# A change to a kernel

A Trainium2 kernel in Tile. Each change is traced through the code before it is run; then its result is given, and at the end why.

## The inputs

From the reference program:

~~~python
D_MODEL = 1024
BATCH = 1
SEQ = 512
DEPTH = 2
A_HEADS = 8
A_HEAD_DIM = 64
A_WIDTH = A_HEADS * A_HEAD_DIM
A_DECAY_LORA = 64
A_ICLR_LORA = 64
A_GATE_LORA = 128
A_GN_EPS = 64e-5
A_SIZES = (A_WIDTH, A_WIDTH, A_WIDTH, A_DECAY_LORA, A_ICLR_LORA, A_GATE_LORA)
A_COLS = sum(A_SIZES)
B_HEADS = 4
B_KEY_DIM = 64
B_VAL_DIM = 128
B_KEY_WIDTH = B_HEADS * B_KEY_DIM
B_VAL_WIDTH = B_HEADS * B_VAL_DIM
B_GATE_LORA = 16
B_GATE_TAU = 16.0
B_CHUNK = 64
B_NORM_EPS = 1e-5
B_SIZES = (B_KEY_WIDTH, B_KEY_WIDTH, B_VAL_WIDTH, B_VAL_WIDTH, B_GATE_LORA)
B_COLS = sum(B_SIZES)
EVEN_COLS = A_COLS + B_COLS
EVEN_OUT = A_WIDTH + B_VAL_WIDTH
C_HEADS = 8
C_HEAD_DIM = 128
C_WIDTH = C_HEADS * C_HEAD_DIM
C_IDX_HEADS = 4
C_IDX_DIM = 64
C_INDEX_TOPK = 256
C_QBLOCK = 128
C_SIZES = (C_WIDTH, C_HEAD_DIM, C_HEAD_DIM, C_IDX_HEADS * C_IDX_DIM, C_IDX_DIM, C_IDX_HEADS)
ODD_COLS = sum(C_SIZES)
ROPE_THETA = 10000.0
N_EXPERTS = 16
N_GROUPS = 4
TOP_K = 2
D_EXPERT = 256
LN_EPS = 1e-5
~~~

The reference program's inputs, by name, type and shape:

~~~text
x: float32 [1, 512, 1024]
w_in_even: float32 [1, 1024, 3344]
a_mu: float32 [1, 1792]
a_w0: float32 [1, 512]
a_w2: float32 [1, 64, 512]
a_a0: float32 [1, 512]
a_a2: float32 [1, 64, 512]
a_g2: float32 [1, 128, 512]
a_kk_scale: float32 [1, 512]
a_ka_scale: float32 [1, 512]
a_r_k: float32 [1, 8, 64]
a_gn_g: float32 [1, 512]
a_gn_b: float32 [1, 512]
b_gate_w2: float32 [1, 16, 256]
b_gate_b: float32 [1, 256]
b_norm_g: float32 [1, 512]
w_out_even: float32 [1, 1024, 1024]
w_in_odd: float32 [1, 1024, 1604]
c_ik_ln_g: float32 [1, 64]
c_ik_ln_b: float32 [1, 64]
w_out_odd: float32 [1, 1024, 1024]
ln1_g: float32 [2, 1024]
ln1_b: float32 [2, 1024]
ln2_g: float32 [2, 1024]
ln2_b: float32 [2, 1024]
router_w: float32 [1024, 16]
router_bias: float32 [16]
exp_w_gate: float32 [2, 16, 1024, 256]
exp_w_up: float32 [2, 16, 1024, 256]
exp_w_down: float32 [2, 16, 256, 1024]
~~~

## The kernel

This version passes the check below. Parts that the changes do not touch are left out, as marked.

~~~python
import math
from contextlib import ExitStack
import numpy as np
import concourse.bass as bass
import concourse.tile as tile
from concourse import mybir
from concourse._compat import with_exitstack
F32 = mybir.dt.float32
F32R = mybir.dt.float32r
I32 = mybir.dt.int32
BF16 = mybir.dt.bfloat16
AF = mybir.ActivationFunctionType
ALU = mybir.AluOpType
AX = mybir.AxisListType
PSUM = bass.MemoryType.PSUM
DRAM = bass.MemoryType.DRAM
P = 128
T = 512
# ... lines 19 to 29 stand in the diff
LN_EPS = 1e-5
PC_MU, PC_W0, PC_A0, PC_KK, PC_KA, PC_RK, PC_GNG, PC_GNB, PC_GB, PC_NG = 0, 14, 18, 22, 26, 30, 34, 38, 42, 44
NPRM = 48
# ... lines 33 to 38 left out
def split_hi_lo(nc, hi, lo, src):
    return (nc.scalar.copy(hi, src),
            nc.vector.tensor_tensor(lo, src, hi.bitcast(F32), op=ALU.subtract))
# ... lines 42 to 44 left out
    nc.tensor.matmul(out, al, bh, start=False, stop=stop)
def layer0_mixers(tc, k, I, dbg):
    nc = tc.nc
# ... lines 48 to 55 stand in the diff
        NV1, NV2, NSM, NSV, NCH = 13, 4, 3, 2, 1
        prm = cst.tile([P, NPRM], F32, name="prm")
        nc.sync.dma_start(prm, I["prm"])
# ... lines 59 to 62 left out
        xh = xp.tile([P, KC, T], F32R, name="xh", tag="xh")
        xl = xp.tile([P, KC, T], F32R, name="xl", tag="xl")
        first = k.w.get(I["w0"][0], cut=2)
        for c in range(KC):
            xr = vp.tile([P, T], F32, name="xr", tag="v", bufs=NV1)
            nc.sync.dma_start(xr, I["xT"][c * P:(c + 1) * P, :])
            split_hi_lo(nc, xh[:, c], xl[:, c], xr)
        def proj_cm(blk, ncol=P):
            wh, wl = (z[:, 0:KC * ncol].rearrange("p (k c) -> p k c", k=KC)
                      for z in (k.w.get(I["w0x"] if ncol < P else I["w0"][blk], KC * ncol) if blk else first))
            o = ps.tile([P, T], F32, name="pj", tag="pj", bufs=2)
            for c in range(KC):
                mm3(nc, o[:ncol], wh[:, c, :ncol], wl[:, c, :ncol], xh[:, c], xl[:, c], c == 0, c == KC - 1)
            return o
        def shifted(blk, dst):
            o = proj_cm(blk)
            tmp = pm.tile([P, T + 1], F32, name="shtmp", tag="shtmp")
            nc.gpsimd.memset(tmp[:, 0:1], 0.0)
            nc.scalar.activation(tmp[:, 1:T + 1], o, AF.Copy, scale=col(PC_MU, blk))
            nc.vector.scalar_tensor_tensor(dst, o, mcol(PC_MU, blk), tmp[:, 0:T], op0=ALU.mult, op1=ALU.add)
        xwa = pm.tile([P, T], F32, name="xwa", tag="xwa", bufs=1)
        shifted(0, xwa)
        xg = pm.tile([P, T], F32, name="xg", tag="xg", bufs=1)
        shifted(1, xg)
        if dbg:
            dbg("pm_xwa", xwa); dbg("pm_xg", xg)
# ... lines 89 to 96 left out
        rst = cload("c_rst", [P, T])
# ... lines 98 to 105 left out
        nc.scalar.activation(xg, xg, AF.Sigmoid)
        V = lambda name: vp.tile([P, T], F32, name=name, tag="v", bufs=NV1)
        V2 = lambda name: v2p.tile([P, T], F32, name=name, tag="v2", bufs=NV2)
        SM = lambda name, shape=(P, T): ps.tile(list(shape), F32, name=name, tag="sm", bufs=NSM)
        SV = lambda name, shape=(P, T): ps.tile(list(shape), F32, name=name, tag="sv", bufs=NSV)
        tt, stt, ts = nc.vector.tensor_tensor, nc.vector.scalar_tensor_tensor, nc.vector.tensor_scalar
# ... lines 112 to 118 left out
        def spread(small, n, V=V, SM=SM, eng=nc.gpsimd):
            w = V("sprd").rearrange("p (i e d) -> p i e d", i=NT, e=n)
            eng.tensor_copy(w, small.unsqueeze(3).to_broadcast([P, NT, n, P // n]))
            o = SM("sp")
            for i in range(NT):
# ... lines 124 to 129 stand in the diff
            nc.scalar.activation(sg, zp, AF.Sigmoid, bias=col(PC_W0, p))
            ap_ = SM("ap")
            mm(ap_, wa2[64:128, p * P:(p + 1) * P], xwa[64:128], start=True, stop=True)
# ... lines 133 to 148 left out
            pp = rp.tile([P, 8, 65], F32, name="pp", tag="pp")
# ... lines 150 to 156 left out
            ar = rp.tile([P, NT, 2, P], F32, name="ar", tag="ar")
# ... lines 158 to 184 left out
            AQ = rp.tile([P, 8, 256], F32, name="AQ", tag="AQ")
            R = rp.tile([P, NT, 2, P], F32, name="R", tag="R")
            TK = rp.tile([P, NT, 3, P], F32, name="TK", tag="TK")
# ... lines 188 to 242 left out
        def rwkv_solve(d):
            p, AQ, R, TK, xbd, ar, pp, yks, bon = (d[n] for n in ("p", "AQ", "R", "TK", "xbd", "ar", "pp", "yks", "bon"))
            U = sp.tile([P, NT, 2, P], F32, name="U", tag="U")
            for e in range(2):
# ... lines 247 to 259 left out
                z2 = SV("z2", (P, NT, P))
# ... lines 261 to 298 left out
            yp = SV("yp")
# ... lines 300 to 396 left out
        def gla_out():
# ... lines 398 to 404 left out
            for h in range(4):
# ... lines 406 to 413 left out
                if dbg:
                    dbg(f"yb{h}", k.y[:, 4 + h])
        st = [None] * 4
        for tok in L0_ORDER.split():
            if tok[0] == "p":
                st[int(tok[1])] = rwkv_pair(int(tok[1]))
            elif tok[0] == "s":
                rwkv_solve(st[int(tok[1])])
            elif tok[0] == "h":
                gla_heads(int(tok[1]))
            elif tok == "v":
                gla_v()
            elif tok == "c":
                k.constants(V)
            elif tok == "w":
                es2.close()
# ... lines 430 to 432 left out
def behind(tc, a, b, wait=False):
    c, r = mybir.DependencyClass, mybir.DependencyReason
    info = mybir.DependencyInfo(c.Sync, r.DATA) if wait else mybir.DependencyInfo(c.NoSync, r.DATA)
# ... lines 436 to 454 stand in the diff
            if self.flight and len(self.loads) >= self.flight:
                behind(self.tc, ld, self.loads[-self.flight], wait=True)
            self.loads.append(ld)
# ... lines 458 to 464 stand in the diff
    v = pool.tile(shape, F32, name=tag + "v", tag=tag + "v")
    nc.vector.tensor_scalar(v, src, scale, eps, op0=ALU.mult, op1=ALU.add)
# ... lines 467 to 479 left out
    for hf in range(2):
# ... lines 481 to 490 left out
def ln_root(nc, sm, mv, v, y, _=None):
# ... lines 492 to 496 left out
def out_proj_ln(tc, k, L, sm, hp, proj, g, b, order):
    nc = tc.nc
    gw, gs, bw = k.gw[L]
    stt = nc.vector.scalar_tensor_tensor
    B, R, HT, LG = {}, {}, {}, {}
# ... lines 502 to 506 left out
    def turn(i, hf):
        if hf == 0:
            HT[i] = hp.tile([P, KC, P], F32, name="hT", tag="hT")
        tp = k.ps.tile([P, 4, P], F32, name="htp", tag="sm", bufs=3)
        for c in range(4):
            cc = hf * 4 + c
            nc.tensor.transpose(tp[:, c], k.h[:, i, cc * P:(cc + 1) * P], k.ident)
        k.turned = nc.scalar.copy(HT[i][:, hf * 4:hf * 4 + 4], tp)
# ... lines 515 to 520 left out
        R[i] = ln_root(nc, sm, *m)
# ... lines 522 to 524 left out
        k.late = [nc.scalar.activation(t, k.eps, AF.Sigmoid)]
# ... lines 526 to 541 left out
    def rest():
# ... lines 543 to 555 left out
        def late():
# ... lines 557 to 559 left out
    before = None
    for i, hf in order:
# ... lines 562 to 587 left out
    for L in range(2):
# ... lines 589 to 597 left out
def route(nc, k, rp, sm, hp, lg, rest, dbg=None):
    tt, stt, ts = nc.vector.tensor_tensor, nc.vector.scalar_tensor_tensor, nc.vector.tensor_scalar
    R = lambda name, *sh, dt=F32: sm.tile([P] + list(sh), dt, name=name, bufs=1)
    K = lambda name, *sh, dt=F32: k.rp.tile([P] + list(sh), dt, name=name, tag=name)
# ... lines 602 to 607 left out
    pr = R("rpr", 16, 6)
# ... lines 609 to 611 left out
    gs = R("rgs", NT, 4)
    nc.vector.tensor_reduce(gs.rearrange("p i g -> p (i g)"), pr, axis=AX.X, op=ALU.max)
    gm, ing = R("rgm", NT, 1), R("ring", NT, 4)
    nc.vector.tensor_reduce(gm, gs, axis=AX.X, op=ALU.max)
    tt(ing, gs, gm.to_broadcast([P, NT, 4]), op=ALU.is_equal)
    tt(ing, ing, k.desc[:, None, 12:16].to_broadcast([P, NT, 4]), op=ALU.mult)
    nc.vector.tensor_reduce(gm, ing, axis=AX.X, op=ALU.max)
    tt(ing, ing, gm.to_broadcast([P, NT, 4]), op=ALU.not_equal)
    selm = R("rselm", NT, 16)
# ... lines 621 to 623 left out
    m8, r2, r1 = R("rm8", NT, 8), R("rr2", NT, 16), R("rr1", NT, 16)
# ... lines 625 to 629 left out
    M = R("rM", NT, 16, dt=BF16)
    ts(M, r2, BIG, None, op0=ALU.is_equal)
    cum = k.ps.tile([P, NT + 1, 16], F32, name="cum", tag="ch", bufs=1)
    for i in range(NT + 1):
        for j in range(min(i + 1, NT)):
            nc.tensor.matmul(cum[:, i], k.tri if j == i else k.ones, M[:, j], start=j == 0, stop=j == min(i, NT - 1))
# ... lines 636 to 639 left out
    OH = R("roh", 2, NT, 16)
    ts(OH[:, 0], r1, BIG, None, op0=ALU.is_equal)
    stt(OH[:, 1], r2, BIG, OH[:, 0], op0=ALU.is_equal, op1=ALU.subtract)
    L = K("rL", 2, NT, 3, 16, dt=F32R)
    tt(L[:, :, :, 0], OH, k.tok1.unsqueeze(3).to_broadcast([P, 2, NT, 16]), op=ALU.mult)
# ... lines 645 to 651 stand in the diff
    def lists(a, b):
        for n in range(8):
            nc.tensor.matmul(lst[:, a:b].rearrange("p a e -> p (a e)"), E[:, n // NT, n % NT],
                             L[:, n // NT, n % NT, a:b].rearrange("p a e -> p (a e)"), start=n == 0, stop=n == 7)
    lists(0, 1)
    tgt = K("rtgt", 16, dt=I32)
    ts(tgt, lst[:, 0], 1024.0, None, op0=ALU.add)
    gv, den, gf = R("rgv", 2, NT, 1), R("rden", NT, 1), R("rgf", 2, NT, 16)
    tt(tmp, s[:, None].to_broadcast([P, 2, NT, 16]), OH, op=ALU.mult)
    nc.vector.tensor_reduce(gv, tmp, axis=AX.X, op=ALU.add)
    tt(den, gv[:, 0], gv[:, 1], op=ALU.add)
    ts(den, den, ALPHA, None, op0=ALU.mult)
# ... lines 664 to 666 left out
    nc.scalar.copy(L[:, :, :, 1], gf)
    tt(L[:, :, :, 2], gf, L[:, :, :, 1].bitcast(F32), op=ALU.subtract)
    lists(1, 3)
    dl = K("rdl", NT, 2)
    for i in range(NT):
        ts(dl[:, i], lst[:, 0, 14:16], 1024.0 - P * i, None, op0=ALU.add)
    gate = K("rgate", 16)
    nc.scalar.copy(gate, lst[:, 1])
    tt(gate, gate, lst[:, 2], op=ALU.add)
    cnt = K("rcnt", 16)
    nc.vector.tensor_copy(cnt, cum[:, NT])
    mxc = R("rmxc", 1)
    nc.vector.tensor_reduce(mxc, cnt, axis=AX.X, op=ALU.max)
    ovf = K("rovf", 1, dt=I32)
    k.late.append(ts(ovf, mxc, 128.0, None, op0=ALU.is_gt))
    k.route = (rk, L, cnt, ovf, tgt, gate, dl)
    if dbg:
        dbg("r_gate", gate)
def overflow_lists(nc, k, rp):
    tt, stt, ts = nc.vector.tensor_tensor, nc.vector.scalar_tensor_tensor, nc.vector.tensor_scalar
    rk, Lr, cnt = k.route[:3]
    R = lambda name, *sh, dt=F32: rp.tile([P] + list(sh), dt, name=name)
    LB = R("oLB", 2, 3, 16)
    fl = R("ofl", 3, 16)
    for b in range(3):
        lst = k.ps.tile([P, 3, 16], F32, name="olst", tag="sm", bufs=3)
        n_ = 0
        for q in range(2):
            for i in range(NT):
                d = rp.tile([P, 1], F32, name="od", tag="od", bufs=2)
                ts(d, rk[:, q, i], -128.0 * (b + 1), None, op0=ALU.add)
                e_ = rp.tile([P, P], F32R, name="re", tag="re", bufs=2)
                ts(e_, k.iota, d, None, op0=ALU.is_equal)
# ... lines 700 to 704 left out
        ts(fl[:, b], cnt, 128.0 * (b + 1), None, op0=ALU.is_gt)
    f48 = fl.rearrange("p b e -> p (b e)")
    zero, inc, oh = R("ozero", 48), R("oinc", 48), R("ooh", 48)
    nc.vector.memset(zero, 0.0)
    nc.vector.tensor_tensor_scan(inc, f48, zero, 0.0, op0=ALU.add, op1=ALU.add)
    ecol = R("oecol", 3, 16)
    ts(ecol, k.desc[:, None, :].to_broadcast([P, 3, 16]), -1.0, 16.0, op0=ALU.mult, op1=ALU.add)
    tmp = R("otmp", 48)
    V = R("oV", 3, 7)
    srcs = [LB[:, 0].rearrange("p b e -> p (b e)"), LB[:, 1].rearrange("p b e -> p (b e)"), ecol.rearrange("p b e -> p (b e)")]
    for n in range(7):
        stt(oh, inc, float(n + 1), f48, op0=ALU.is_equal, op1=ALU.mult)
        for j, v in enumerate(srcs):
            tt(tmp, v, oh, op=ALU.mult)
            nc.vector.tensor_reduce(V[:, j, n:n + 1], tmp, axis=AX.X, op=ALU.add)
    tgt, ex = R("otgt", 7, dt=I32), R("oex", 7, dt=I32)
    ts(tgt, V[:, 0], 1024.0, None, op0=ALU.add)
    nc.vector.tensor_copy(ex, V[:, 2])
    return tgt, V[:, 1], ex
def overflow_block(nc, k, I, L, xp, hp, yp, xg, tgt, gate, ex, n):
    tt, stt = nc.vector.tensor_tensor, nc.vector.scalar_tensor_tensor
    e = nc.sync.value_load(ex[0:1, n:n + 1], min_val=0, max_val=15)
    nc.gpsimd.indirect_dma_start(out=xg, out_offset=None, in_=k.hD,
                                 in_offset=bass.IndirectOffsetOnAxis(ap=tgt[:, n:n + 1], axis=0),
                                 bounds_check=T - 1, oob_is_err=False)
    xT = xp.tile([P, KC, P], F32, name="oxT", tag="xgh")
    for hf in range(2):
        tp = k.ps.tile([P, 4, P], F32, name="oxtp", tag="sm", bufs=3)
        for c in range(4):
            cc = hf * 4 + c
            nc.tensor.transpose(tp[:, c], xg[:, cc * P:(cc + 1) * P], k.ident)
        nc.scalar.copy(xT[:, hf * 4:hf * 4 + 4], tp)
    gu = k.ps.tile([P, 512], F32, name="ogu", tag="pj", bufs=2)
    for j in range(4):
        w = xp.tile([P, 1024], F32, name="ow", tag="xgl")
        nc.sync.dma_start(w, I["wgu"][L, bass.ds(e, 1), :, j * 1024:(j + 1) * 1024].rearrange("o p c -> (o p) c"))
        for c2 in range(2):
            c = 2 * j + c2
            nc.tensor.matmul(gu, xT[:, c], w[:, c2 * 512:c2 * 512 + 512], start=c == 0, stop=c == KC - 1)
    sg = hp.tile([P, 256], F32, name="osg", tag="sg")
    nc.scalar.activation(sg, gu[:, 0:256], AF.Sigmoid)
    tt(sg, gu[:, 0:256], sg, op=ALU.mult)
    hh = hp.tile([P, 256], F32, name="ohh", tag="ohh", bufs=1)
    stt(hh, sg, gate[:, n:n + 1], gu[:, 256:512], op0=ALU.mult, op1=ALU.mult)
    tp = k.ps.tile([P, 2, P], F32, name="ohtp", tag="sm", bufs=3)
    for f in range(2):
        nc.tensor.transpose(tp[:, f], hh[:, f * P:(f + 1) * P], k.ident)
    ht = hp.tile([P, 2, P], F32, name="oht", tag="hth")
    nc.scalar.copy(ht, tp)
    wd = []
    for f in range(2):
        w = xp.tile([P, 1024], F32, name="ow", tag="xgl")
        nc.sync.dma_start(w, I["wdn"][L, bass.ds(e, 1), f].rearrange("o p c -> (o p) c"))
        wd.append(w)
    ys = yp.tile([P, D], F32, name="oys", tag="ys")
    for hf in range(2):
        cs = slice(hf * 512, hf * 512 + 512)
        yo = k.ps.tile([P, 512], F32, name="oyo", tag="sv", bufs=2)
        for f in range(2):
            nc.tensor.matmul(yo, ht[:, f], wd[f][:, cs], start=f == 0, stop=f == 1)
        nc.scalar.copy(ys[:, cs], yo)
    nc.gpsimd.indirect_dma_start(out=k.Y, out_offset=bass.IndirectOffsetOnAxis(ap=tgt[:, n:n + 1], axis=0),
                                 in_=ys, in_offset=None, bounds_check=T - 1, oob_is_err=False, compute_op=ALU.add)
def moe_ln(tc, k, I, L, w, xgp, xgs, tail, dbg):
    nc = tc.nc
    tt, stt = nc.vector.tensor_tensor, nc.vector.scalar_tensor_tensor
    with ExitStack() as es:
        pool = lambda name, bufs=1, **kw: es.enter_context(tc.tile_pool(name=f"{name}{L}", bufs=bufs, reuse_waits="tile", **kw))
        yp, rp, hp, xp = pool("my", 2), pool("mr"), pool("mh", 2), pool("mx", 2)
        tgt, gate, dl = k.route[4:]
        X, H = {}, {}
        def gather(e):
            xg = xgs[e % 3]
            nc.gpsimd.indirect_dma_start(out=xg, out_offset=None, in_=k.hD,
                                         in_offset=bass.IndirectOffsetOnAxis(ap=tgt[:, e:e + 1], axis=0),
                                         bounds_check=T - 1, oob_is_err=False)
            xh = xp.tile([P, KC, P], F32R, name="xgh", tag="xgh")
            xl = xp.tile([P, KC, P], F32R, name="xgl", tag="xgl")
            for hf in range(2):
                tp = k.ps.tile([P, 4, P], F32, name="xtp", tag="sm", bufs=3)
                for c in range(4):
                    cc = hf * 4 + c
# ... lines 787 to 799 stand in the diff
                    mm3(nc, gu, xh[:, c], xl[:, c], wh[:, cs], wl[:, cs], c == 0, c == KC - 1)
            sg = hp.tile([P, 256], F32, name="sg", tag="sg")
            nc.scalar.activation(sg, gu[:, 0:256], AF.Sigmoid)
            tt(sg, gu[:, 0:256], sg, op=ALU.mult)
            hh = hp.tile([P, 256], F32, name="hh", tag="hh")
            stt(hh, sg, gate[:, e:e + 1], gu[:, 256:512], op0=ALU.mult, op1=ALU.mult)
            H[e] = hh
        def hid_t(e):
            hh = H.pop(e)
# ... lines 809 to 811 left out
            hth = hp.tile([P, 2, P], F32R, name="hth", tag="hth")
            htl = hp.tile([P, 2, P], F32R, name="htl", tag="htl")
            split_hi_lo(nc, hth, htl, tp)
            H[e] = hth, htl
        def down(e):
# ... lines 817 to 823 stand in the diff
                cs = slice(hf * 512, hf * 512 + 512)
                yo = k.ps.tile([P, 512], F32, name="yo", tag="sv", bufs=2)
                for f in range(2):
                    mm3(nc, yo, hth[:, f], htl[:, f], wd[f][0][:, cs], wd[f][1][:, cs], f == 0, f == 1)
                if e >= 14:
                    split_hi_lo(nc, ys[0][:, cs], ys[1][:, cs], yo)
                else:
                    nc.scalar.copy(ys[:, cs], yo)
            if e >= 14:
                Y.append(ys)
                return
            nc.gpsimd.indirect_dma_start(out=k.Y, out_offset=bass.IndirectOffsetOnAxis(ap=tgt[:, e:e + 1], axis=0),
                                         in_=ys, in_offset=None, bounds_check=T - 1, oob_is_err=False, compute_op=ALU.add)
        Y = []
        def further():
            ov = nc.values_load(k.route[3][0:1, 0:1], min_val=0, max_val=1)
            with tc.If(ov > 0):
# ... lines 841 to 865 stand in the diff
        Z = [zp.tile([P, D], F32, name="z", tag="tl") for _ in range(NT)]
        for i in range(NT):
            ld = nc.sync.dma_start(Z[i], k.Y[i * P:(i + 1) * P, :])
        g, b = xgs[1], xgs[2]
        for v, n in ((g, "ln2g"), (b, "ln2b")):
            k.last_load = nc.sync.dma_start(v, I[n][L:L + 1, :].partition_broadcast(P))
            behind(tc, k.last_load, ld)
        S, X, ZP = {}, {}, {}
        def total(i):
            ZP[i] = [k.ps.tile([P, 512], F32, name="zt", tag=("pj", "sv")[i % 2], bufs=2) for _ in range(2)]
            for hf, zp_ in enumerate(ZP[i]):
                cs = slice(hf * 512, hf * 512 + 512)
                nc.tensor.matmul(zp_, k.ident, Z[i][:, cs], start=True, stop=False)
                for o, y in zip(onehot, Y):
# ... lines 880 to 891 left out
        def finish(i):
            X[i] = k.h[:, i] if L == 0 else Z[i]
            stt(X[i], Z[i], S[i][1], b, op0=ALU.mult, op1=ALU.add)
# ... lines 895 to 900 left out
        def gain(i):
            stt(Z[i], Z[i], -0.5, g, op0=ALU.mult, op1=ALU.mult)
            X[i] = k.h[:, i] if L == 0 else Z[i]
            nc.gpsimd.tensor_tensor(X[i], Z[i], b, op=ALU.add)
        for i in range(NT):
            total(i)
        step = {"s": stats, "c": centre, "r": root, "f": finish, "n": norm, "g": gain, "d": lambda i: done(i, X[i])}
        with tc.manual_schedule(engines={mybir.EngineType.DVE}):
            for tok in TAIL[L].split():
                step[tok[0]](int(tok[1]))
def bvec(nc, pool, src, name, n=D):
    t = pool.tile([P, n], F32, name=name)
    nc.sync.dma_start(t, src.partition_broadcast(P))
# ... lines 914 to 920 stand in the diff
        for hf in range(2):
            tp = k.ps.tile([P, 4, P], F32, name="x1tp", tag="sm", bufs=3)
# ... lines 923 to 929 stand in the diff
def dsa(tc, k, I, es, weights, xt, dbg):
    nc = tc.nc
    tt, stt, ts = nc.vector.tensor_tensor, nc.vector.scalar_tensor_tensor, nc.vector.tensor_scalar
    mm = nc.tensor.matmul
    ps = k.ps
    SM = lambda name, shape=(P, 512): ps.tile(list(shape), F32, name=name, tag="sm", bufs=3)
# ... lines 936 to 943 stand in the diff
    ikT = cst.tile([P, T], F32, name="ikT")
    iw = cst.tile([P, NT, 4], F32, name="iw")
    def chunks(name, grp, ncol, lo=None):
        n = 1024 // ncol
        n0 = len(w.loads)
        cw = [w.get(I[name][grp, :, j * n * ncol:min(KC, (j + 1) * n) * ncol], min(KC - j * n, n) * ncol, lo)
              for j in range((KC + n - 1) // n)]
# ... lines 951 to 957 stand in the diff
    ikg, ikb = bvec(nc, cst, I["ikg"], "ikg", 64), bvec(nc, cst, I["ikb"], "ikb", 64)
    def rope(dst, src, tab, nh, hd):
        h2 = hd // 2
        cosb = tab[:, 0:1].unsqueeze(1).to_broadcast([P, nh, 2, h2])
# ... lines 962 to 973 stand in the diff
        for c in range(KC):
            wh, wl = wch(c)
            mm3(nc, o[:, 0:ncol], xh[:, c], xl[:, c], wh, wl, c == 0, c == KC - 1)
        return o
    oik = cst.tile([P, NT, 68], F32, name="oik")
    def kvi(i, wch):
        tsl = slice(i * P, (i + 1) * P)
        o = proj(i, wch, 324)
        kr = wk.tile([P, 1, P], F32, name="kr", tag="kr")
        rope(kr, o[:, 0:128].unsqueeze(1), rq[:, i], 1, 128)
        nc.scalar.copy(vt[:, i], o[:, 128:256])
        nc.scalar.copy(oik[:, i], o[:, 256:324])
        tp = SM("tpk", (P, P))
        nc.tensor.transpose(tp, kr[:, 0], k.ident)
        nc.scalar.copy(kT[:, tsl], tp)
    def iq(i, wch):
        tsl = slice(i * P, (i + 1) * P)
        o = proj(i, wch, 256)
        iqr = wk.tile([P, 4, 64], F32, name="iqr", tag="iqr")
        rope(iqr, o[:, 0:256].rearrange("p (h d) -> p h d", h=4), ri[:, i], 4, 64)
        tp = SM("tpi", (P, 2, P))
        for q in range(2):
            nc.tensor.transpose(tp[:, q], iqr[:, 2 * q:2 * q + 2].rearrange("p h d -> p (h d)"), k.ident)
        nc.scalar.copy(iqT[:, :, tsl], tp)
    def ik():
        o = oik
        ts(iw, o[:, :, 64:68], 1.0 / 16.0, None, op0=ALU.mult)
# ... lines 1001 to 1008 left out
        z = wk.tile([P, NT, 64], F32, name="ikz", tag="iqr")
        tt(z, o[:, :, 0:64], bc(mv[:, :, 0:1]), op=ALU.subtract)
# ... lines 1011 to 1022 stand in the diff
            (nc.gpsimd if a_ else nc.vector).tensor_tensor(z2[:, :, a_].rearrange("p i (a d) -> p i a d", a=2), a, b, op=ALU.add)
        tp = SM("tpik", (P, NT, P))
        for i in range(NT):
            nc.tensor.transpose(tp[:, i], z2[:, i].rearrange("p a d -> p (a d)"), k.ident)
        nc.scalar.copy(ikT.rearrange("p (i t) -> p i t", i=NT), tp)
    qT, mb = {}, {}
    def q(i, hg, wch):
# ... lines 1030 to 1036 stand in the diff
            nc.tensor.transpose(tp[:, h], qr[:, h], k.ident)
        nc.scalar.copy(qT[i][:, hg * 4:hg * 4 + 4], tp)
    def select(i):
        N = (i + 1) * P
# ... lines 1041 to 1052 stand in the diff
            else:
                stt(acc[:, 0:N], rl[:, 0:N], iw[:, i, h:h + 1], acc[:, 0:N], op0=ALU.mult, op1=ALU.add)
        tt(acc[:, i * P:N], acc[:, i * P:N], cm, op=ALU.add)
        for r in range(16):
            m8 = sm.tile([P, 8], F32, name="m8", tag="m8")
            nc.vector.max(m8, acc[:, 0:N])
            nc.vector.match_replace(acc[:, 0:N], m8, acc[:, 0:N], -3e38)
# ... lines 1060 to 1066 stand in the diff
        ol = xt.tile([P, D], F32R, name="tl", tag="tl").rearrange("p (c t) -> p c t", c=KC)
        for hg in range(2):
            PT = [at.tile([P, 4, P], F32, name="PT", tag="PT", bufs=4) for _ in range(i + 1)]
            Lm = []
            for h in range(4):
                lm = at.tile([P, T], F32, name="Lm", tag="Lm", bufs=4)
# ... lines 1073 to 1077 left out
                ts(mx, mx, -sc, None, op0=ALU.mult)
# ... lines 1079 to 1081 left out
                Lm.append(lm)
            for j in range(i + 1):
                tp = SM("ptp", (P, 4, P))
                for h in range(4):
                    nc.tensor.transpose(tp[:, h], Lm[h][:, j * P:(j + 1) * P], k.ident)
                nc.scalar.copy(PT[j], tp)
            op_ = ps.tile([P, 4, P], F32, name="ao", tag="ch", bufs=1)
# ... lines 1089 to 1096 stand in the diff
        iq(i, wb)
# ... lines 1098 to 1105 stand in the diff
                q(i, hg, wq[hg])
        elif tok[0] == "s":
            select(i)
# ... lines 1109 to 1112 left out
    if dbg:
        for i in range(NT):
            dbg(f"att{i}", O[i][0].bitcast(F32))
    return w, hp, lambda c, i: (O[i][0][:, c], O[i][1][:, c])
@with_exitstack
def tile_trunk(ctx, tc, I, out, dbg=None):
    nc = tc.nc
    k = Ctx()
    k.I = I
    k.ps = ctx.enter_context(tc.tile_pool(name="ps", bufs=1, space=PSUM))
    cp = ctx.enter_context(tc.tile_pool(name="cp", bufs=1))
    dp = ctx.enter_context(tc.tile_pool(name="dp0", bufs=1, space=DRAM))
    k.ident = load_const(nc, cp, I, "c_ident", [P, P])
    hy = cp.tile([P, KC * T], F32, name="hy")
    k.rp = ctx.enter_context(tc.tile_pool(name="rp", bufs=1))
    k.y = hy.rearrange("p (c t) -> p c t", c=KC)
    k.h = hy.rearrange("p (i d) -> p i d", i=NT)
    trunk(tc, ctx, k, I, out, dp, dbg)
def trunk(tc, ctx, k, I, out, dp, dbg):
    nc = tc.nc
    with ExitStack() as es:
        def pool(name, bufs=1, to=es, **kw):
            return to.enter_context(tc.tile_pool(name=name, bufs=bufs, reuse_waits="tile", **kw))
        rc = rp = k.rp
        def constants(V):
# ... lines 1138 to 1141 left out
            k.iota = load_const(nc, k.rp, I, "c_iota", [P, P])
# ... lines 1143 to 1161 left out
        def gather_bufs(xgp):
            xgs = [xgp.tile([P, D], F32, name=f"xg{j}", tag=f"xg{j}") for j in range(3)]
            return xgs
        def load_wo(L, w, js, lo=None):
# ... lines 1166 to 1173 left out
        def mixer_out(L, proj, to, hp, order, vec):
            sm = pool(f"sm{L}", 2, to)
            g, b = vec
            for v, n in ((g, "ln1g"), (b, "ln1b")):
                nc.sync.dma_start(v, I[n][L:L + 1, :].partition_broadcast(P))
            with tc.manual_schedule(engines={mybir.EngineType.DVE, mybir.EngineType.Pool}):
                rest = out_proj_ln(tc, k, L, sm, hp, proj, g, b, order)
                route(nc, k, rp, sm, hp, k.lg, rest, dbg)
            if dbg:
                dbg(f"h{L}", k.h); dbg(f"lg{L}", k.lg)
        with ExitStack() as ex:
            with ExitStack() as e1:
                e2 = e1.enter_context(ExitStack())
                k.xp, k.pm = (e2.enter_context(tc.tile_pool(name=n, bufs=b)) for n, b in (("l0x", 1), ("l0pm", 2)))
                o = Ctx()
                def out_first():
                    few = pool("wraw", FEW, e1, side="right")
                    spl = pool("wspl0", NSPL, e1, side="right")
                    o.w = w = Weights(tc, [(few, FEW)], spl, FLIGHT)
                    o.few = few
                    o.yh = k.xp.tile([P, KC, T], F32R, name="yh", tag="xh")
                    o.yl = k.xp.tile([P, KC, T], F32R, name="yl", tag="xl")
                    o.yt = lambda c, i: tuple(z[:, c, i * P:(i + 1) * P] for z in (o.yh, o.yl))
                    for c in YORDER[:-1]:
                        split_hi_lo(nc, o.yh[:, c], o.yl[:, c], k.y[:, c])
                    o.wo = load_wo(0, w, (2, 3, 0, 1))
                    for i in PART:
                        nc.vector.scalar_tensor_tensor(half(i, 0), resid(i, 0), ALPHA, products(o.wo, o.yt, i, 0, YORDER[:-1]),
                                                       op0=ALU.mult, op1=ALU.add)
                def resid(i, hf):
                    x = k.pm.tile([P, T + 1], F32, name="xr", tag="shtmp")[:, 0:T]
                    nc.sync.dma_start(x, I["x"][i * P:(i + 1) * P, hf * 512:hf * 512 + 512])
                    return x
                def proj(i, hf):
                    if hf or i not in PART:
                        nc.vector.scalar_tensor_tensor(half(i, hf), resid(i, hf), ALPHA, products(o.wo, o.yt, i, hf, YORDER),
                                                       op0=ALU.mult, op1=ALU.add)
                    else:
                        nc.vector.tensor_tensor(half(i, hf), half(i, hf), products(o.wo, o.yt, i, hf, YORDER[-1:]), op=ALU.add)
                k.out_first = out_first
# ... lines 1214 to 1248 stand in the diff
    out = np.zeros((len(blocks), P, KC, P), w.dtype)
    for b, idx in enumerate(blocks):
        out[b] = w[:, idx].reshape(KC, P, P).transpose(1, 0, 2)
    return out.reshape(len(blocks), P, KC * P)
def host_layout(inp):
    A = {n: np.asarray(v) for n, v in inp.items()}
    I = {}
    x = A["x"][0]
    I["x"] = x
    I["xT"] = np.ascontiguousarray(x.T)
    r = lambda a, n: list(range(a, a + n))
# ... lines 1260 to 1263 left out
    mu_blocks = list(blocks)
# ... lines 1265 to 1274 left out
    for base, n, cnt in ((PC_W0, "a_w0", 4), (PC_A0, "a_a0", 4), (PC_KK, "a_kk_scale", 4), (PC_KA, "a_ka_scale", 4),
                         (PC_RK, "a_r_k", 4), (PC_GNG, "a_gn_g", 4), (PC_GNB, "a_gn_b", 4), (PC_GB, "b_gate_b", 2),
                         (PC_NG, "b_norm_g", 4)):
        prm[:, base:base + cnt] = A[n][0].reshape(cnt, P).T
# ... lines 1279 to 1286 left out
    I["wgu"] = np.ascontiguousarray(wg).reshape(2, 16, P, KC * 512)
# ... lines 1288 to 1292 left out
        I[n] = np.ascontiguousarray(z).reshape(g, P, KC * len(cols) // g)
# ... lines 1294 to 1316 left out
    same = (s // 64) == (t // 64)
# ... lines 1318 to 1336 left out
    arrays, I = {}, {}
# ... lines 1338 to 1340 left out
        I[name] = nc.dram_tensor(f"in_{name}_dram", a.shape, mybir.dt.from_np(a.dtype), kind="ExternalInput").ap()
# ... lines 1342 to 1346 left out
~~~

## The check

Each version is built for the chip and then run in the instruction-level simulator with its race detector on. The run must end, and the outputs must be finite and agree with the reference within bounds. A version can fail by a data race, a semaphore race, a deadlock, NaN or inf, wrong values, a read of memory that it has not written, or a refusal by the build. The simulator fills memory that was never written with NaN and refuses most reads of bytes that still belong to an earlier tile. Tile gives a tile its slot at its first write; tiles of one tag take their slots in the order in which the code first writes them, while other ready work may be reordered; a deadlock over slots is found when the kernel is built. The race detector takes semaphore waits and drains, with what follows from them, as order. Queue order serves between TensorE's matmuls and transposes, except in the row-tile case below; on another engine it does not order a compute instruction's write after an earlier compute instruction's read, whatever the distance. It also counts as data races, when nothing orders them, two engines on one PSUM bank and 32-partition quadrant, reads included; two matmuls from different row tiles of one tiling mode into one bank and quadrant; and two Pool instructions in which different Q7 cores both read or both write the same 16 partitions, the cores being counted from each operand's start partition. A wait on an engine's compute instruction covers its earlier compute instructions. Most reads of SBUF or PSUM bytes last written under another tensor's name are refused, padding included.

## Change 1, to the kernel above

~~~diff
--- before.py
+++ after.py
@@ -19,11 +19,17 @@
 D = 1024
 NT = T // P
 KC = D // P
-FEW = 3
+FEW = 8
 L0_ORDER = "p0 p1 c s0 v p2 h0 s1 p3 h1 s2 o s3 w"
 YORDER = [4, 5, 6, 7, 0, 1, 2, 3]
 PART = (2, 3, 0, 1)
-NRAW, NSPL, FLIGHT = (14, 4, 11, 10), 6, 3
+NRAW, NSPL, FLIGHT = (11, 4, 11, 2, 3), 5, 3
+HSLOT = ((2, 3, 0, 1), (0, 3, 2, 1))
+FUR = 8
+NPRE, LO0 = (0, 2), (0, 1, 2, 3)
+DORDER, ORD1 = "q0 s3 a0 q3 s2 q2 a3 s1 q1 a2 a1", (0, 3, 2, 1)
+ROPE, LO1 = 512, "pvvp"
+XB, PAD = 0, 2
 TAIL = ["s0 c0 r0 f0 s1 n1 d0 s2 n2 g1 s3 g2 d1 c3 r3 f3 d2 d3", "s0 c0 r0 f0 d0 s1 n1 s2 n2 g1 s3 g2 c3 r3 f3 d1 d2 d3"]
 CDEC = math.exp(-0.5)
 ALPHA = 4.0 ** 0.25
@@ -48,8 +54,10 @@
     with ExitStack() as es:
         pool = lambda name, bufs=1, to=es, **kw: to.enter_context(tc.tile_pool(name=name, bufs=bufs, **kw))
         xp, pm, cst, sml = k.xp, k.pm, pool("l0c"), pool("l0sm")
-        v2p, sp, rp, dr = pool("l0v2"), pool("l0s"), pool("l0r", 2), pool("l0d", 2, space=DRAM)
+        v2p, sp, dr = pool("l0v2"), pool("l0s"), pool("l0d", 2, space=DRAM)
+        rp1 = pool("l0r1")
         es2 = es.enter_context(ExitStack())
+        rps = pool("l0r0", 1, es2), rp1
         k.w = Weights(tc, [(pool("l0wr", 2, es2), 2)], pool("l0ws", 2, es2))
         vp, ln, kq = pool("l0v", 1, es2), pool("l0ln", 1, es2), pool("l0kq", 2, es2)
         ps = k.ps
@@ -124,6 +132,7 @@
                 nc.tensor.transpose(o[:, i * P:(i + 1) * P], w[:, i].rearrange("p e d -> p (e d)"), ident)
             return o
         def rwkv_pair(p):
+            rp = rps[p % 2]
             zp = SM("zp")
             mm(zp, wa2[0:64, p * P:(p + 1) * P], xwa[0:64], start=True, stop=True)
             sg = V("sg")
@@ -436,19 +445,23 @@
     tc.add_manual_dep(a.ins, b.ins.name, info, reason="order of transfers")
 class Weights:
     def __init__(self, tc, raws, split, flight=None):
-        self.tc, self.nc, self.split, self.flight = tc, tc.nc, split, flight
+        self.tc, self.nc, self.flight = tc, tc.nc, flight
+        self.splits = split if isinstance(split, list) else [split]
         self.loads = []
         self.rings(raws)
     def rings(self, raws):
-        self.turn, self.n = [p for p, n in raws for _ in range(n)], 0
+        self.turn, self.n = [r for raw in raws for r in ([raw[0]] * raw[1] if isinstance(raw, tuple) else [raw])], 0
+    def pair(self):
+        self.splits.append(self.splits.pop(0))
+        return [self.splits[-1].tile([P, 1024], F32R, name=n, tag=n) for n in ("wh", "wl")]
     def slot(self):
         self.n += 1
-        return self.turn[(self.n - 1) % len(self.turn)]
+        s = self.turn[(self.n - 1) % len(self.turn)]
+        return s if isinstance(s, bass.AP) else s.tile([P, 1024], F32, name="wr", tag="wr")
     def get(self, src, n=1024, lo=None, cut=1, late=()):
         nc = self.nc
-        r = self.slot().tile([P, 1024], F32, name="wr", tag="wr")
-        h = self.split.tile([P, 1024], F32R, name="wh", tag="wh")
-        l = self.split.tile([P, 1024], F32R, name="wl", tag="wl")
+        r = self.slot()
+        h, l = self.pair()
         for j in range(cut):
             s = slice(j * n // cut, (j + 1) * n // cut)
             ld = nc.sync.dma_start(r[:, s], src[:, s])
@@ -458,7 +471,7 @@
             with ExitStack() as es:
                 for ins in late:
                     es.enter_context(self.tc.issue_after(ins.ins))
-                nc.scalar.copy(h[:, s], r[:, s])
+                self.hi = nc.scalar.copy(h[:, s], r[:, s])
                 (lo or nc.vector).tensor_tensor(l[:, s], r[:, s], h[:, s].bitcast(F32), op=ALU.subtract)
         return h, l
 def rsqrt_col(nc, pool, src, scale, eps, shape, tag):
@@ -645,7 +658,7 @@
     tmp, rk = R("rtmp", 2, NT, 16), K("rk", 2, NT, 1)
     tt(tmp, cum[:, None, 0:NT].to_broadcast([P, 2, NT, 16]), OH, op=ALU.mult)
     nc.vector.tensor_reduce(rk, tmp, axis=AX.X, op=ALU.add)
-    E = hp.tile([P, 2, NT, P], F32R, name="rE", tag="hT")
+    E = k.E or hp.tile([P, 2, NT, P], F32R, name="rE", tag="hT")
     for q in range(2):
         tt(E[:, q], k.iota[:, None, :].to_broadcast([P, NT, P]), rk[:, q].to_broadcast([P, NT, P]), op=ALU.is_equal)
     lst = k.ps.tile([P, 3, 16], F32, name="lst", tag="sm", bufs=3)
@@ -787,13 +800,15 @@
                     nc.tensor.transpose(tp[:, c], xg[:, cc * P:(cc + 1) * P], k.ident)
                 split_hi_lo(nc, xh[:, hf * 4:hf * 4 + 4], xl[:, hf * 4:hf * 4 + 4], tp)
             X[e] = xh, xl
-        def gate_up(e, mid=None):
+        W = {}
+        def chunk(e, j):
+            return w.get(I["wgu"][L, e, :, j * 1024:(j + 1) * 1024], lo=nc.gpsimd if (j in LO0 if e == 0 else j == (1 if e > 13 else 3)) else None,
+                         late=k.late if e < 2 and (e or j > 1) else ())
+        def gate_up(e):
             xh, xl = X.pop(e)
             gu = k.ps.tile([P, 512], F32, name="gu", tag="pj", bufs=2)
             for j in range(4):
-                if j == 2 and mid:
-                    mid()
-                wh, wl = w.get(I["wgu"][L, e, :, j * 1024:(j + 1) * 1024], lo=nc.gpsimd if j == 3 or e == 0 else None, late=k.late if e < 2 and (e or j > 1) else ())
+                wh, wl = W.pop((e, j), None) or chunk(e, j)
                 for c2 in range(2):
                     c = 2 * j + c2
                     cs = slice(c2 * 512, c2 * 512 + 512)
@@ -817,7 +832,7 @@
             hth, htl = H.pop(e)
             wd = [w.get(I["wdn"][L, e, f], late=k.late if e < 2 else ()) for f in range(2)]
             if e >= 14:
-                ys = tuple(w.split.tile([P, D], F32R, name=n, tag=n) for n in ("wh", "wl"))
+                ys = w.pair()
             else:
                 ys = yp.tile([P, D], F32, name="ys", tag="ys")
             for hf in range(2):
@@ -841,25 +856,28 @@
                 tgt2, gate2, ex = overflow_lists(nc, k, rp)
                 for n in range(7):
                     overflow_block(nc, k, I, L, xp, hp, yp, xgs[0], tgt2, gate2, ex, n)
+        for j in range(NPRE[L]):
+            W[0, j] = chunk(0, j)
+        if FUR == -2:
+            further()
         gather(0)
         gather(1)
-        onehot = [xgp.tile([P, NT, P], F32R, name=f"onehot{j}") for j in range(2)]
+        if FUR == -1:
+            further()
+        E = k.E or xgp.tile([P, 2, NT, P], F32R, name="onehot")
+        onehot = [E[:, j] for j in range(2)]
         for j, o in enumerate(onehot):
             tt(o, k.iota[:, None, :].to_broadcast([P, NT, P]), dl[:, :, j:j + 1].to_broadcast([P, NT, P]), op=ALU.is_equal)
         gate_up(0)
         for e in range(16):
-            if e == 15:
+            if e == FUR:
                 further()
             hid_t(e)
             if e + 2 < 16:
                 gather(e + 2)
-            if e + 1 < 15:
+            if e + 1 < 16:
                 gate_up(e + 1)
-                down(e)
-            elif e == 14:
-                gate_up(15, lambda: down(14))
-            else:
-                down(15)
+            down(e)
     zp, done = tail()
     with ExitStack() as es:
         sm = es.enter_context(tc.tile_pool(name=f"msm{L}", bufs=2, reuse_waits="tile"))
@@ -914,7 +932,7 @@
     return t
 def x1_split(nc, k, open_pool):
     xt = k.x1p = open_pool()
-    k.x1 = []
+    k.x1, k.split = [], {}
     def done(i, x):
         h = xt.tile([P, D], F32R, name="th", tag="th").rearrange("p (c t) -> p c t", c=KC)
         l = xt.tile([P, D], F32R, name="tl", tag="tl").rearrange("p (c t) -> p c t", c=KC)
@@ -923,7 +941,7 @@
             for c in range(4):
                 cc = hf * 4 + c
                 nc.tensor.transpose(tp[:, c], x[:, cc * P:(cc + 1) * P], k.ident)
-            last = split_hi_lo(nc, h[:, hf * 4:hf * 4 + 4], l[:, hf * 4:hf * 4 + 4], tp)
+            k.split[i, hf] = last = split_hi_lo(nc, h[:, hf * 4:hf * 4 + 4], l[:, hf * 4:hf * 4 + 4], tp)
         k.x1.append((h, l))
         k.after = last
     return xt, done
@@ -936,8 +954,14 @@
     SV = lambda name, shape=(P, 512): ps.tile(list(shape), F32, name=name, tag="sv", bufs=2)
     pool = lambda name, bufs=1, **kw: es.enter_context(tc.tile_pool(name=name, bufs=bufs, side="right", reuse_waits="tile", **kw))
     at, sm, wk, cst = pool("da", 2), pool("ds", 2), pool("dw", 2), pool("dc")
+    pool("pad").tile([P, PAD * 256], F32, name="pad")
     w = weights()
     hp = pool("dh")
+    turns = [0] * 4
+    def part(j):
+        turns[j] += 1
+        return k.room[j][:, turns[j] % 2 * 512:turns[j] % 2 * 512 + 512]
+    LOS = [nc.gpsimd if c == "p" else None for c in LO1]
     kT = cst.tile([P, T], F32, name="kT")
     vt = cst.tile([P, NT, P], F32, name="vt")
     iqT = hp.tile([P, 2, T], F32, name="iqT", tag="hT")
@@ -951,7 +975,8 @@
         behind(tc, w.loads[n0], k.last_load)
         k.last_load = w.loads[-1]
         return lambda c: tuple(z[:, (c % n) * ncol:(c % n + 1) * ncol] for z in cw[c // n])
-    wa = chunks("w1a", 0, 324)
+    wa = chunks("w1a", 0, 324, LOS[0])
+    if XB: behind(tc, k.split[XB, 0][0], w.hi)
     rq = load_const(nc, cst, I, "c_ropeq", [P, NT, 2, 64])
     ri = load_const(nc, cst, I, "c_ropei", [P, NT, 2, 32])
     cm = load_const(nc, cst, I, "c_caus", [P, P])
@@ -962,12 +987,12 @@
         sinb = tab[:, 1:2].to_broadcast([P, nh, h2])
         s4 = src.rearrange("p h (a d) -> p h a d", a=2)
         v = lambda z: z[:, 0:nh * hd].rearrange("p (h a d) -> p h a d", h=nh, a=2)
-        a = v(wk.tile([P, 512], F32, name="rpa", tag="rpa"))
+        a = v(part(0))
         tt(a, s4, cosb, op=ALU.mult)
-        b = v(wk.tile([P, 512], F32, name="rpb", tag="rpb", bufs=1))
+        b = v(k.room[3][:, 0:512])
         stt(b[:, :, 0], s4[:, :, 1], -1.0, sinb, op0=ALU.mult, op1=ALU.mult)
         tt(b[:, :, 1], s4[:, :, 0], sinb, op=ALU.mult)
-        nc.gpsimd.tensor_tensor(dst.rearrange("p h (a d) -> p h a d", a=2), a, b, op=ALU.add)
+        (nc.gpsimd if nh * hd > ROPE else nc.vector).tensor_tensor(dst.rearrange("p h (a d) -> p h a d", a=2), a, b, op=ALU.add)
     def proj(i, wch, ncol):
         o = ps.tile([P, 512], F32, name="pq", tag="pj", bufs=2)
         xh, xl = k.x1[i]
@@ -1011,12 +1036,12 @@
         tt(z, z, bc(rs), op=ALU.mult)
         tt(z, z, ikg[:, None, :].to_broadcast([P, NT, 64]), op=ALU.mult)
         tt(z, z, ikb[:, None, :].to_broadcast([P, NT, 64]), op=ALU.add)
-        z2 = wk.tile([P, NT, 2, 64], F32, name="ikz2", tag="qr")
+        z2 = part(1).rearrange("p (i a d) -> p i a d", i=NT, a=2)
         v = lambda y: y[:, 0:NT * 64].rearrange("p (i a d) -> p i a d", i=NT, a=2)
-        a = v(wk.tile([P, 512], F32, name="rpa", tag="rpa"))
+        a = v(part(0))
         z4 = z.rearrange("p i (a d) -> p i a d", a=2)
         tt(a, z4, ri[:, :, 0:1].to_broadcast([P, NT, 2, 32]), op=ALU.mult)
-        b = v(wk.tile([P, 512], F32, name="rpb", tag="rpb", bufs=1))
+        b = v(k.room[3][:, 0:512])
         stt(b[:, :, 0], z4[:, :, 1], -1.0, ri[:, :, 1], op0=ALU.mult, op1=ALU.mult)
         tt(b[:, :, 1], z4[:, :, 0], ri[:, :, 1], op=ALU.mult)
         for a_ in range(2):
@@ -1030,7 +1055,7 @@
         if hg == 0:
             qT[i] = at.tile([P, 8, P], F32, name="qT", tag="qT")
         o = proj(i, wch, 512)
-        qr = wk.tile([P, 4, P], F32, name="qr", tag="qr")
+        qr = part(1).rearrange("p (h d) -> p h d", h=4)
         rope(qr, o.rearrange("p (h d) -> p h d", h=4), rq[:, i], 4, 128)
         tp = SM("tpq", (P, 4, P))
         for h in range(4):
@@ -1041,12 +1066,12 @@
         if i == 0:
             mb[0] = cm
             return
-        acc = wk.tile([P, T], F32, name="acc", tag="acc", bufs=1)
+        acc = k.room[3][:, 512:1024]
         for h in range(4):
             hs = slice(64 * (h % 2), 64 * (h % 2) + 64)
             sp = SV("isc")
             mm(sp[:, 0:N], iqT[hs, h // 2, i * P:(i + 1) * P], ikT[hs, 0:N], start=True, stop=True)
-            rl = wk.tile([P, T], F32, name="rl", tag="rl")
+            rl = part(2)
             nc.scalar.activation(rl[:, 0:N], sp[:, 0:N], AF.Relu)
             if h == 0:
                 ts(acc[:, 0:N], rl[:, 0:N], iw[:, i, h:h + 1], None, op0=ALU.mult)
@@ -1060,7 +1085,7 @@
         mb[i] = at.tile([P, T], F32, name="mb", tag="mb")
         ts(mb[i][:, 0:N], acc[:, 0:N], -3e38, -1e30, op0=ALU.not_equal, op1=ALU.mult)
     sc = 128.0 ** -0.5
-    O = []
+    O = {}
     def attend(i):
         N = (i + 1) * P
         oh = xt.tile([P, D], F32R, name="th", tag="th").rearrange("p (c t) -> p c t", c=KC)
@@ -1089,8 +1114,8 @@
             for j in range(i + 1):
                 mm(op_.rearrange("p h t -> p (h t)"), vt[:, j], PT[j].rearrange("p h t -> p (h t)"), start=j == 0, stop=j == i)
             split_hi_lo(nc, oh[:, hg * 4:hg * 4 + 4], ol[:, hg * 4:hg * 4 + 4], op_)
-        O.append((oh, ol))
-    wb = chunks("w1b", 0, 256, nc.gpsimd)
+        O[i] = oh, ol
+    wb = chunks("w1b", 0, 256, LOS[1])
     for i in range(NT):
         kvi(i, wa)
     for i in range(NT):
@@ -1098,8 +1123,8 @@
         if i == 0:
             ik()
     with tc.issue_after(k.after[0].ins), tc.issue_after(k.after[1].ins):
-        wq = [chunks("w1q", 0, 512), chunks("w1q", 1, 512, nc.gpsimd)]
-    for tok in "q0 s1 q1 a0 s2 q2 a1 s3 q3 a2 a3".split():
+        wq = [chunks("w1q", 0, 512, LOS[2]), chunks("w1q", 1, 512, LOS[3])]
+    for tok in DORDER.split():
         i = int(tok[1])
         if tok[0] == "q":
             for hg in range(2):
@@ -1214,35 +1239,43 @@
                 layer0_mixers(tc, k, I, dbg)
                 w, few, c = o.w, o.few, YORDER[-1]
                 split_hi_lo(nc, o.yh[:, c], o.yl[:, c], k.y[:, c])
-                raws = [(pool("wraw0", NRAW[0], e1, side="right"), NRAW[0]), (few, FEW)]
+                raws = [(few, FEW), (pool("wraw0", NRAW[0], e1, side="right"), NRAW[0])]
                 w.rings(raws)
                 xgp = pool("xg0_", 1, e1, side="right")
                 xgs = gather_bufs(xgp)
+                k.E = xgp.tile([P, 2, NT, P], F32R, name="rE")
                 nc.gpsimd.memset(xgs[0], 0.0)
                 mixer_out(0, proj, e2, pool("hTp", 1, e2), [(i, hf) for i in (2, 3, 0, 1) for hf in range(2)], xgs[1:])
                 e2.close()
-                w.rings(raws + [(pool("wraw0b", NRAW[1], e1, side="right"), NRAW[1])])
-                moe_ln(tc, k, I, 0, w, xgp, xgs,
-                       lambda: x1_split(nc, k, lambda: pool("x1t", NT, ex)), dbg)
+                elow = e1.enter_context(ExitStack())
+                low = pool("wrawb", NRAW[1], elow)
+                w.rings(raws + [(low, NRAW[1])] + [k.h[:, i] for i in HSLOT[0]])
+                moe_ln(tc, k, I, 0, w, xgp, xgs, lambda: elow.close() or x1_split(nc, k, lambda: pool("x1t", NT, ex)), dbg)
             if dbg:
                 dbg("x1", k.h)
+            few = pool("wraw1", 3, side="right")
+            room = pool("room", side="right")
+            k.room = [room.tile([P, D], F32, name=f"room{j}") for j in range(4)]
             with ExitStack() as e1:
-                w, hp, yt = dsa(tc, k, I, e1, lambda: Weights(tc, [(pool("wraw1", 3, e1, side="right"), 3)], pool("wspl1", 8, e1, side="right")),
-                                k.x1p, dbg)
+                w, hp, yt = dsa(tc, k, I, e1, lambda: Weights(tc, [(few, 3)], [p for n in (5, 3) for p in [pool(f"wspl{n}", n, e1, side="right")] * n]), k.x1p, dbg)
                 lnp = pool("lnp1", 1, e1)
+                k.E = None
                 wo = load_wo(1, w, range(NT), nc.gpsimd)
                 def proj(i, hf):
                     nc.vector.scalar_tensor_tensor(half(i, hf), half(i, hf), ALPHA, products(wo, yt, i, hf, range(KC)),
                                                    op0=ALU.mult, op1=ALU.add)
-                mixer_out(1, proj, e1, hp, [(i, hf) for i in range(NT) for hf in range(2)],
+                mixer_out(1, proj, e1, hp, [(i, hf) for i in ORD1 for hf in range(2)],
                           [lnp.tile([P, D], F32, name=n) for n in ("ln1g", "ln1b")])
         with ExitStack() as e1:
+            right = lambda name, n: (pool(name, n, e1, side="right"), n)
+            raws = [(few, 3)] + k.room + [right("wraw2", NRAW[2])]
             xgp = pool("xg1_", 1, e1, side="right")
             xgs = gather_bufs(xgp)
             for xg in xgs:
                 nc.gpsimd.memset(xg, 0.0)
-            w = Weights(tc, [(pool(f"wraw2{n}", NRAW[n], e1, side="right"), NRAW[n]) for n in (2, 3)],
-                        pool("wspl2", NSPL, e1, side="right"), FLIGHT)
+            spl = right("wspl2", NSPL)[0]
+            raws += [k.h[:, i] for i in HSLOT[1]] + [right("wraw3", NRAW[3]), right("wraw4", NRAW[4])]
+            w = Weights(tc, raws, spl, FLIGHT)
             moe_ln(tc, k, I, 1, w, xgp, xgs, lambda: (
                 pool("zt", NT, e1), lambda i, x: nc.sync.dma_start(out[i * P:(i + 1) * P, :], x)), dbg)
 def _blocks(w, blocks):
~~~

### Trace

1. Hunks in order.
- Constants: `FEW` 3→8, `NSPL` 6→5, new `NRAW`, `HSLOT`, `FUR = 8`, `NPRE`, `LO0`, `DORDER`, `ROPE`, `XB`, `PAD`.
- Layer 0 mixer: `l0r` (2 bufs) becomes `l0r0` inside `es2` plus `l0r1`; `rwkv_pair` picks by `p % 2`.
- `Weights`: several split pools, and raw slots may be fixed APs.
- `route`: `E` may be `k.E`.
- `moe_ln`: `chunk` and `W`; `down` takes `ys` by `w.pair()`; `further()` moves from `e == 15` to `e == FUR`; `onehot` is cut from one tile; the loop tail is simplified.
- `x1_split` records `k.split`. `dsa`: scratch is cut from `k.room`, a pad pool, new token order, `O` is a dict.
- `trunk`: `wrawb` in `elow`, `few`/`room` in `es`, `k.h` rows as raw slots.

2. Mixer pools. `p0`, `p2` write pool `l0r0`; `p1`, `p3` write `l0r1`. Before, two slots rotated over the same pairs. Does `es2.close()` free a slot still needed? The order ends `... s2 o s3 w`; `l0r0` holds pairs 0 and 2, both solved by `s2`, and token `w` comes after `s3`. The printed lines raise no objection; other uses of the name `rp` would lie in lines left out.

3. Raw slots. In `rings`, a tuple expands to its pool n times and anything else stays a single slot; `slot` returns an AP as it is. Does loading into `k.h[:, i]` destroy h? The layer 0 experts read `k.hD` by gather, and `k.h[:, i]` is next written by `stt(X[i], ...)` in `finish` or by `gain`. In layer 1 `X[i] = Z[i]`. The printed readers come earlier in program order, so Tile holds the load behind them. MoE loads fill all 1024 columns before `nc.scalar.copy(h[:, s], r[:, s])` reads them.

4. `k.E` in layer 0: `[P, 2, NT, P]` F32R, first the route's `E`, then `onehot`. The second `tt(o, k.iota...)` is a tracked write after the `lists` matmuls read it. Layer 1 sets `k.E = None` before `mixer_out`, so each use allocates its own tile. Same tensor name for write and read; closed.

5. Split pairs, `NSPL = 5`. For the last experts: `gate_up(15)` takes four pairs in turn, each released after its chunk; `down(14)` takes two `wd` pairs and one `ys` pair, which stays in `Y`; `down(15)` takes two more and one more `ys`. The peak is about 1 + 2 + 1 = 4 held, which fits 5. How many pairs `load_wo` holds is in left-out lines.

6. The moved `further()`. Which tiles are live when it is reached at `e == 8`? Trips:
- Before the loop: `gather(0)`, `gather(1)`, `gate_up(0)`.
- e=0: `gather(2)`, `gate_up(1)`, `down(0)`.
- e=7: `gather(9)`, `gate_up(8)`, `down(7)`.
- e=8: `further()` first, then `hid_t(8)`, `gather(10)`, `gate_up(9)`.

So at `further()`, `X[9]` is written by `split_hi_lo(nc, xh..., xl..., tp)` and its remaining readers, the `mm3` calls of `gate_up(9)`, come later. `X[8]` is already read. In the old place, e=15, `gate_up(15)` had run at e=14, so `X` was empty.

7. Slots of tag `xgl`. `xp` is `pool("mx", 2)`: two slots. `X[9].xl` holds one. Inside the `tc.If`, `overflow_block` uses the same tag: `w = xp.tile([P, 1024], F32, name="ow", tag="xgl")`. In the gate/up loop each `ow` is done after its two matmuls, so one free slot serves. In the down part:
- `for f in range(2)`: load `ow` f=0, load `ow` f=1, `wd.append(w)`.
- Matmuls: hf=0 reads `wd[0]`, `wd[1]`; hf=1 reads `wd[0]`, `wd[1]`.

`wd[0]` is still needed at hf=1, after `wd[1]` was needed at hf=0, so both must be held together: 1 + 2 = 3 tiles on 2 slots. Tag `xgh` is harmless: one `oxT` at a time beside `X[9].xh`.

8. Can `X[9].xl` be released first? Question: may the scheduler run `gate_up(9)` ahead of the If? Its `gu` has tag `pj`, and the If's `ogu` has tag `pj` and is written earlier in the code; first writes of a tag keep code order, so `gu(9)` cannot be written before `ogu`. The If is scheduled as one unit, so nothing outside can be slipped between `ogu` and `wd[1]`. Can `X[9].xl` instead take its slot after the If? No: it too has tag `xgl` and is first written before every `ow`. Hence `wd[1]` waits for `X[9].xl`, whose readers wait for the If, which waits for `wd[1]`. The cycle exists at build time, whether or not the branch would be taken at run time.

9. `chunk` with `NPRE = (0, 2)`: in layer 1, `W[0, 0]` and `W[0, 1]` hold two pairs of five and `gate_up(0)` pops them. No shortage.

10. `dsa` scratch. `part(j)` alternates two 512-column halves of `room{j}`, one tensor each, so accesses are tracked. `b` takes `k.room[3][:, 0:512]` and `acc` takes 512:1024, disjoint. In `DORDER`, `a0` comes after `q0`, `a3` after `q3` and `s3`, and only two `qT` are live at once (0 and 3 around `q3`, where `a0` is already done). `mb[0]` is missing if `a0` needs it before `s0`; no `s0` token is in either order, and the old order had `s1` before `a0` without `s0` too, with the mask lines left out. It cannot be decided here, and it would come after the build.

11. Weighing. The slot cycle on `xgl` arises in layer 0's `moe_ln` already, on every schedule, and is met while the kernel is built. No space or operand fault is established from printed lines. The forecast is a deadlock over slots: the overflow branch at expert 8 needs two `xgl` slots while expert 9's gathered low half holds one of the two.

Verdict before the run: it deadlocks (chance of passing: 6 in 100).

### Result

The version deadlocked.

~~~text
DeadlockException: Deadlock detected!
Tile wh_5484 (needed by I-5487, InstTensorCopy from kernel.py::474) is waiting for a slot of tag 'wh' (without tag= or offset=, a tile's tag is its name) of pool 'wspl0' (bufs=5); all of that tag's slots are held by wh_5426, wh_5437, wh_5449, wh_5461, wh_5478.
Tile oxT_4935 (needed by I-4726, BassTileConditionalBlock from kernel.py::855) is waiting for a slot of tag 'xgh' of pool 'mx0' (bufs=2); only 1 of that tag's slots is held (by xgh_4612), but this control-flow block can't start until as many are free as its body uses.
Tile wr_6004 (needed by I-6007, InstDMACopy from kernel.py::467) is waiting for a slot of tag 'wr' (without tag= or offset=, a tile's tag is its name) of pool 'wraw' (bufs=8); all of that tag's slots are held by wr_5483, wr_5536, wr_5548, wr_5560, wr_5572, wr_5927, wr_5980, wr_5992.
If the tiles on a line above must be live at the same time, raise bufs= for their tag or give some of them another tag.
  line 1376, in kernel: with tile.TileContext(nc) as tc:
~~~

## Trying a fix

The second line names the fault: the If cannot start until its xgh slots are free, and xgh_4612 holds one of two. Step 8 found the cycle, but on xgl; step 7 called xgh harmless. A block waits for all slots its body uses: seven oxT rotate over both xgh slots, and ow over both xgl slots. At e=7 gather(9) fills X[9], whose readers in gate_up(9) come behind the If. FUR = 8 set it off. The wh line (gate_up(9)'s four pairs, down(8)'s first) and the wr line (likely loads run ahead) are probably victims. With these tags and their two slots kept, the repair must have no `X` alive at the If. Postponing gather(9) does that at expert 8 without more space; larger pools would cost it. The FUR == -1 branch has the same slip.

~~~diff
--- before.py
+++ after.py
@@ -863,6 +863,4 @@
         gather(0)
         gather(1)
-        if FUR == -1:
-            further()
         E = k.E or xgp.tile([P, 2, NT, P], F32R, name="onehot")
         onehot = [E[:, j] for j in range(2)]
@@ -873,6 +871,8 @@
             if e == FUR:
                 further()
+                if e + 1 < 16:
+                    gather(e + 1)
             hid_t(e)
-            if e + 2 < 16:
+            if e + 2 < 16 and e + 1 != FUR:
                 gather(e + 2)
             if e + 1 < 16:
~~~

At e=8 X[8] has been read by gate_up(8) and X[9] does not exist, so both xgh and both xgl slots can come free. The body's hth, sg, ys and PSUM tags have only earlier readers; H[8] sits in hh, which the body does not use. Afterwards X[9] and X[10] fill two slots. No space is added. The remaining risk is a second fault in the many other hunks, chiefly the room scratch, the split pools or the raw slots in k.h. Chance of passing: 79 in 100.

The patched version passed the check.

The run confirms that the slot cycle is gone and that the check finds no second fault behind it; the patched version was not run on a chip. The patch cures the fault. It keeps the If at expert 8 and gives up the overlap of gather(9) with trip e=7. `FUR = 0` would still need mending: X[1] is held at the If, and `gather(1)` would be issued twice. Dropping the unused `FUR == -1` branch proved nothing.

## Why change 1 failed

The rule that decides the case comes from the message: a control-flow block can start only when as many slots of a tag are free as its body uses. A tile of a tag that the body also uses, written before the block and with remaining reads that cannot be scheduled before it, therefore counts against the block, even where the body's own tiles are used one after another.

Before the change, the `e == 15` place protected these lines: `gate_up(15)` had run at e=14 and had emptied `X`, so no gathered tile was alive at the If.

On a chip. The build stops while the instructions are being ordered, so no program exists and nothing reaches a chip.

The trace in hindsight. Steps 6 and 8 decided it: expert 9's tiles are live across the If, and the `pj` order closes the cycle.

Step 7 is false in "Tag `xgh` is harmless: one `oxT` at a time": the block must find two slots free, and one is held. Its "so one free slot serves", said of the gate/up loop's `ow`, is the same slip: that loop lies in the block, whose `ow` tiles use both `xgl` slots. `xgh` is the tag that the message names; `xgl` is likely blocked too, but unnamed.

Step 10 is false in "0 and 3 around `q3`, where `a0` is already done": `a0` ends the use of `qT[0]`, and the pairs live together are 3 and 2, from `q2` to `a3`, and 2 and 1, from `q1` to `a2`. Its closing words, "it would come after the build", are false too: `mb` is a Python dict, so a missing `mb[0]` would raise while the kernel is traced, before the slots are scheduled.

Steps 2, 5 and 10 rested partly on left-out lines. The patched version keeps the mixer pools, `NSPL = 5` and `DORDER`, and its pass settles those doubts.

To carry over. When a conditional block is moved, list the tiles that are written before its new place and whose remaining reads cannot be scheduled before it, and check that every tag its body shares with them has as many slots free as the whole body uses, even if its own tiles look sequential.
